# A change to a kernel

A Trainium2 kernel in Tile for eight cores. Each change is traced through the code before it is run; then its result is given, and at the end why.

## The inputs

From the reference program:

~~~python
D_MODEL = 1024
BATCH = 1
SEQ = 256
DEPTH = 2
EPS = 1e-6
SB_HEADS = 8
SB_HEAD_DIM = D_MODEL // 16
SB_WIDTH = SB_HEADS * SB_HEAD_DIM
SB_BLOCK = 128
GLA_HEADS = 4
GLA_DV = D_MODEL // 8
GLA_DK = GLA_DV // 2
GLA_KW = GLA_HEADS * GLA_DK
GLA_VW = GLA_HEADS * GLA_DV
GLA_GATE_RANK = 16
GLA_GATE_NORM = 16.0
GLA_CHUNK = 64
AB_SPLITS = [SB_WIDTH, 2 * SB_WIDTH, 3 * SB_WIDTH,
             3 * SB_WIDTH + GLA_KW, 3 * SB_WIDTH + 2 * GLA_KW,
             3 * SB_WIDTH + 2 * GLA_KW + GLA_VW,
             3 * SB_WIDTH + 2 * GLA_KW + 2 * GLA_VW]
AB_IN = 3 * SB_WIDTH + 2 * GLA_KW + 2 * GLA_VW + GLA_GATE_RANK
AB_MIX = SB_WIDTH + GLA_VW
SGU_WIDTH = 2 * D_MODEL
SGU_GROUPS = 8
SGU_GROUP_DIM = SGU_WIDTH // SGU_GROUPS
SGU_CHUNK = 128
PEER_HEADS = 8
PEER_TOPK = 16
N_KEYS = 128
N_EXPERTS = N_KEYS * N_KEYS
PEER_QDIM = 256
PEER_QHALF = PEER_QDIM // 2
PEER_TOKEN_BLOCK = 128
kernel_name = "hybrid_sb_gla_sgu_peer"
_drawn_inputs = setup_float32
def setup_float32(seed: int = 0) -> dict:
    key = jax.random.key(0)
    ks = jax.random.split(key, 20)
    n_even = (DEPTH + 1) // 2
    n_odd = DEPTH // 2
    nrm = jax.random.normal
    f32 = jnp.float32
    return {
        "x": nrm(ks[0], (BATCH, SEQ, D_MODEL), f32),
        "norm_mix": 1.0 + 0.02 * nrm(ks[1], (DEPTH, D_MODEL), f32),
        "norm_ffn": 1.0 + 0.02 * nrm(ks[2], (DEPTH, D_MODEL), f32),
        "ab_w_in": nrm(ks[3], (n_even, D_MODEL, AB_IN), f32) * D_MODEL ** -0.5,
        "ab_w_alpha2": nrm(ks[4], (n_even, GLA_GATE_RANK, GLA_KW), f32) * GLA_GATE_RANK ** -0.5,
        "ab_b_alpha2": 0.1 * nrm(ks[5], (n_even, GLA_KW), f32),
        "ab_gla_norm": 1.0 + 0.02 * nrm(ks[6], (n_even, GLA_VW), f32),
        "ab_w_out": nrm(ks[7], (n_even, AB_MIX, D_MODEL), f32) * AB_MIX ** -0.5,
        "c_w_in": nrm(ks[8], (n_odd, D_MODEL, 2 * SGU_WIDTH), f32) * D_MODEL ** -0.5,
        "c_v_norm": 1.0 + 0.02 * nrm(ks[9], (n_odd, SGU_WIDTH), f32),
        "c_w_spatial": nrm(ks[10], (n_odd, SGU_GROUPS, SGU_CHUNK, SGU_CHUNK), f32) * SGU_CHUNK ** -0.5,
        "c_b_spatial": 1.0 + 0.02 * nrm(ks[11], (n_odd, SGU_GROUPS, SGU_CHUNK), f32),
        "c_w_out": nrm(ks[12], (n_odd, SGU_WIDTH, D_MODEL), f32) * SGU_WIDTH ** -0.5,
        "peer_w_q": nrm(ks[13], (DEPTH, D_MODEL, PEER_HEADS * PEER_QDIM), f32) * D_MODEL ** -0.5,
        "peer_subkeys": nrm(ks[14], (DEPTH, PEER_HEADS, 2, N_KEYS, PEER_QHALF), f32) * PEER_QHALF ** -0.5,
        "peer_u": nrm(ks[15], (DEPTH, N_EXPERTS, D_MODEL), f32) * D_MODEL ** -0.5,
        "peer_v": nrm(ks[16], (DEPTH, N_EXPERTS, D_MODEL), f32) * PEER_HEADS ** -0.5,
        "final_norm": 1.0 + 0.02 * nrm(ks[17], (D_MODEL,), f32),
    }
def setup_float32(seed=0):
    import zlib
    import numpy as np
    out = dict(_drawn_inputs(seed))
    spreads = {}
    factors = {}
    for name, (base, spread) in spreads.items():
        noise = np.random.default_rng([zlib.crc32(name.encode()), seed]).standard_normal(out[name].shape)
        drawn = base * np.exp(spread * noise) if base else spread * noise
        out[name] = __import__('jax').numpy.asarray(drawn.astype(out[name].dtype))
    for name, factor in factors.items():
        out[name] = (out[name] * factor).astype(out[name].dtype)
    return out
def setup_inputs():
    return {k: jnp.asarray(v).astype(jnp.bfloat16) for k, v in setup_float32(0).items()}
~~~

## The kernel

This version passes the check below. Parts that the changes do not touch are left out, as marked.

~~~python
import concourse.bass as bass
import concourse.tile as tile
from concourse import mybir
ALL = ("core_a", "core_b", "hbm")
F32 = mybir.dt.float32
BF = mybir.dt.bfloat16
U16 = mybir.dt.uint16
U32 = mybir.dt.uint32
I32 = mybir.dt.int32
AF = mybir.ActivationFunctionType
OP = mybir.AluOpType
AX = mybir.AxisListType
GROUPS = [list(range(8))]
EPS = 1e-6
NEG = -3.0e38
def input_shard_spec():
    quad = ("core_a", "core_b")
    return {
        "peer_w_q": (None, None, ALL),
        "peer_subkeys": (None, ALL, None, None, None),
        "peer_u": (None, ALL, None),
        "peer_v": (None, ALL, None),
# ... lines 23 to 33 left out
PMASK = 0xFFFFFF00
FR = mybir.dt.float32r
def kernel(tc, ins, outs):
# ... lines 37 to 40 left out
    with ExitStack() as ctx:
        cp = ctx.enter_context(tc.sbuf_pool(name="const", bufs=1))
        wk = ctx.enter_context(tc.sbuf_pool(name="work", bufs=1))
        big = ctx.enter_context(tc.sbuf_pool(name="big", bufs=36))
        ps = ctx.enter_context(tc.psum_pool(name="ps", bufs=4))
        pt = ctx.enter_context(tc.psum_pool(name="pt", bufs=2))
        py = ctx.enter_context(tc.psum_pool(name="py", bufs=2))
        ctx.enter_context(tc.manual_schedule(engines={mybir.EngineType.SP, mybir.EngineType.PE}))
        def psum(shape, dt=F32):
            return ps.tile(shape, dt, name="pg")
        def warm(n):
            t = py.tile([128, 128], F32, name="yp")
            for _ in range(n):
                nc.tensor.matmul(t[:], lhsT=ident[:], rhs=ident[:], start=True, stop=True)
        def lnexp():
            nc.scalar.preload_act_table_set("natural_log_exp_and_others")
        gst = cp.tile([32, 128], BF, name="gst")
        nc.scalar.dma_start(out=gst[0:16, :], in_=ins["norm_mix"].rearrange("l (j c) -> (l j) c", c=128))
        nc.scalar.dma_start(out=gst[16:32, :], in_=ins["norm_ffn"].rearrange("l (j c) -> (l j) c", c=128))
        xt = wk.tile([128, 2, 1024], BF, name="yrecv")
# ... lines 61 to 63 left out
        winb = wk.tile([128, 8, 576], BF, name="winb")
        win = cp.tile([128, 8, 576], FR, name="win")
# ... lines 66 to 68 left out
        pieces = [
            (320, 64, pid * 64 + 2560),
            (0, 64, pid * 64),
            (64, 64, g * 64 + 1536),
            (128, 64, pid * 64 + 512),
            (192, 64, g * 64 + 1792),
# ... lines 75 to 84 left out
        xot = cp.tile([128, 2, 128], BF, name="xot")
        nc.sync.dma_start(out=xot[:], in_=xsrc[:, :, bass.ds(pid * 128, 128)])
        wal = cp.tile([16, 64], BF, name="wal")
        nc.sync.dma_start(out=wal[:], in_=ins["ab_w_alpha2"][0])
        vec = cp.tile([128, 3], BF, name="vec")
# ... lines 90 to 94 left out
        wo = cp.tile([128, 8, 128], BF, name="wo")
# ... lines 96 to 98 left out
        def load_u(l, rng):
            for i in rng:
                t = big.tile([128, 1024], BF, name="b")
                nc.sync.dma_start(out=t[:], in_=ins["peer_u"][l, i * 128:(i + 1) * 128, :])
                uraw[l][i] = t
        def load_v(l, rng):
            for i in rng:
                t = big.tile([128, 1024], BF, name="b")
                nc.sync.dma_start(out=t[:], in_=ins["peer_v"][l, i * 128:(i + 1) * 128, :])
                vt[l][i] = t
        def flip_u(l, rng, act_only=False):
            for i in rng:
                tp = pt.tile([128, 1024], BF, name="tr")
                for j in range(8):
                    nc.tensor.transpose(tp[:, j * 128:(j + 1) * 128], uraw[l][i][:, j * 128:(j + 1) * 128], ident[:])
                t = big.tile([128, 8, 128], BF, name="b")
                if i % 3 and not act_only:
                    nc.vector.tensor_copy(t[:], tp[:].rearrange("p (j e) -> p j e", j=8))
                else:
                    nc.scalar.activation(t[:], tp[:].rearrange("p (j e) -> p j e", j=8), AF.Copy)
                uT[l][i] = t
        def hold_loads(ap):
            t = wk.tile([1, 8], ap.dtype, name="hold", bufs=4)
            nc.sync.dma_start(out=t[:], in_=ap)
        def load_route(l):
            sk = wk.tile([128, 2, 128], BF, name="sk")
            nc.sync.dma_start(out=sk[:], in_=ins["peer_subkeys"][l, 0].rearrange("h n d -> n h d"))
            wqb = wk.tile([128, 8, 256], BF, name="wqb")
            nc.sync.dma_start(out=wqb[:], in_=ins["peer_w_q"][l].rearrange("(j p) c -> p j c", p=128))
            return sk, wqb
        raw0 = load_route(0)
        load_u(0, range(13))
        cwb = wk.tile([128, 8, 512], BF, name="winb")
        ident = cp.tile([128, 128], BF, name="ident")
        nc.gpsimd.memset(ident[:], 0.0)
        nc.gpsimd.affine_select(out=ident[:], in_=ident[:], compare_op=OP.not_equal, fill=1.0, base=0,
                                pattern=[[-1, 128]], channel_multiplier=1)
        ones = cp.tile([128, 128], BF, name="ones")
        nc.vector.memset(ones[:], 1.0)
        onesr = cp.tile([128, 128], FR, name="onesr")
        nc.vector.tensor_copy(onesr[:], ones[:])
        onesd = cp.tile([128, 128], BF, name="onesd")
        nc.vector.memset(onesd[:], 1.0 / 1024.0)
        onesv = cp.tile([128, 128], BF, name="onesv")
        nc.vector.memset(onesv[:], 1.0 / 128.0)
        tri = cp.tile([128, 128], BF, name="tri")
        nc.gpsimd.affine_select(out=tri[:], in_=ones[:], compare_op=OP.is_ge, fill=0.0, base=0,
                                pattern=[[-1, 128]], channel_multiplier=1)
        negm = cp.tile([128, 384], BF, name="negm")
        nc.gpsimd.memset(negm[:], -1.0)
        for o in (0, 256):
            nc.gpsimd.affine_select(out=negm[:, o:o + 128], in_=negm[:, o:o + 128], compare_op=OP.is_gt, fill=0.0,
                                    base=0, pattern=[[1, 128]], channel_multiplier=-1)
        biasm = cp.tile([128, 128], BF, name="biasm")
        nc.gpsimd.memset(biasm[:], 0.0)
        nc.gpsimd.affine_select(out=biasm[:], in_=biasm[:], compare_op=OP.is_gt, fill=-1.0e30, base=0,
                                pattern=[[1, 128]], channel_multiplier=-1)
        cmf = cp.tile([128, 128], BF, name="cmf")
        nc.gpsimd.affine_select(out=cmf[:], in_=ones[:], compare_op=OP.is_ge, fill=0.0, base=0,
                                pattern=[[1, 128]], channel_multiplier=-1)
        nc.gpsimd.memset(cmf[0:64, 64:128], 0.0)
        epst = cp.tile([128, 1], F32, name="epst")
        nc.vector.memset(epst[:], EPS)
        scT = wk.tile([128, 2, 128], BF, name="scT")
        nc.vector.memset(scT[:], 0.0)
        k2 = wk.tile([128, 3, 64], BF, name="k2")
        nc.vector.memset(k2[:], 0.0)
        def rstd_from(dst, src, scale):
            nc.scalar.activation(dst, src, AF.Ln, bias=epst[0:dst.shape[0], 0:1], scale=scale)
            nc.scalar.activation(dst, dst, AF.Exp, scale=-0.5)
        def rstd_small(ms, scale):
            y = wk.tile([128, 2], F32, name="ny", bufs=2)
            rstd_from(y[:], ms, scale)
            return y
        ss = wk.tile([128, 2], F32, name="ss")
        ta = wk.tile([128, 4, 256], F32, name="o1")
        tb = wk.tile([128, 4, 256], F32, name="o2")
        td = wk.tile([128, 4, 256], F32, name="sq")
        te = wk.tile([128, 1024], F32, name="ws", bufs=2)
        qn, kn, gn, la_a = (ta[:, k] for k in range(4))
        la_m, bc, eb, en = (tb[:, k] for k in range(4))
        kd, rg, eg, scanm = (td[:, k] for k in range(4))
        za = te[:, 0:384]
        S32 = te[:, 384:768].rearrange("p (c d) -> p c d", c=3)
        nc.vector.memset(scanm[:], 1.0)
        for c in range(4):
            nc.vector.memset(scanm[:, c * 64:c * 64 + 1], 0.0)
        junk = wk.tile([128, 1024], BF, name="ws", bufs=2)
        rs0 = wk.tile([128, 2], F32, name="rs0")
        xg = wk.tile([128, 8, 258], FR, name="xall")[:, :, 0:256]
        for i in range(2):
            nc.scalar.activation(junk[:], xt[:, i], AF.Square, accum_out=ss[:, i:i + 1])
        rstd_from(rs0[:], ss[:], 1.0 / 1024.0)
        with tc.manual_schedule(engines={mybir.EngineType.DVE}):
            gp = pt.tile([128, 1024], BF, name="tr")
            nc.tensor.transpose(gp[:, 0:32], gst[:], ident[0:32, 0:32])
            gains = cp.tile([128, 32], F32, name="gains")
            nc.vector.tensor_copy(gains[:], gp[:, 0:32])
            for i in range(2):
                tp = pt.tile([128, 1024], BF, name="tr")
                for j in range(8):
                    nc.tensor.transpose(tp[:, j * 128:(j + 1) * 128], xt[:, i, j * 128:(j + 1) * 128], ident[:])
                nc.vector.tensor_tensor(xg[:, :, i * 128:(i + 1) * 128], tp[:].rearrange("p (j t) -> p j t", j=8),
                                        gains[:, 0:8].unsqueeze(2).to_broadcast([128, 8, 128]), OP.mult)
            warm(12)
            diag = wk.tile([128, 2, 128], FR, name="diag")
            for i in range(2):
                nc.vector.tensor_scalar(diag[:, i], ident[:], rs0[:, i:i + 1], None, OP.mult)
        vecf = cp.tile([128, 3], F32, name="vecf")
        nc.vector.tensor_copy(vecf[:], vec[:])
        rbp = py.tile([128, 256], F32, name="yp")
        nc.tensor.matmul(rbp[:], lhsT=onesr[:], rhs=diag[:].rearrange("p i t -> p (i t)"), start=True, stop=True)
        rb0 = wk.tile([128, 256], F32, name="rstd")
        nc.scalar.activation(rb0[:], rbp[:], AF.Copy)
        for k, (o, n, s) in enumerate(pieces):
            if k % 2:
                nc.gpsimd.tensor_copy(win[:, :, o:o + n], winb[:, :, o:o + n])
            else:
                nc.scalar.activation(win[:, :, o:o + n], winb[:, :, o:o + n], AF.Copy)
        def proj(m):
            p = psum([128, 256])
            for j in range(8):
                nc.tensor.matmul(p[:], lhsT=win[:, j, m * 128:(m + 1) * 128], rhs=xg[:, j, :], start=j == 0, stop=j == 7)
            return p
        H = slice(64, 128)
        qT = wk.tile([128, 256], BF, name="qT")
        kT = wk.tile([128, 256], BF, name="kT")
        alr = wk.tile([16, 256], BF, name="alr")
        vtok = wk.tile([128, 2, 192], BF, name="vtok")
        pC = proj(2)
        nc.vector.tensor_tensor(alr[:], pC[0:16], rb0[0:16], OP.mult)
        pA = proj(0)
        laps = pt.tile([128, 256], F32, name="tr")
        nc.tensor.matmul(laps[H, :], lhsT=wal[:], rhs=alr[:], start=True, stop=True)
        nc.scalar.activation(la_a[H], laps[H, :], AF.Abs, bias=vecf[H, 0:1])
        nc.scalar.activation(la_a[H], la_a[H], AF.Exp, scale=-1.0)
        nc.scalar.activation(la_a[H], la_a[H], AF.Ln, bias=1.0)
        nc.vector.tensor_scalar(la_m[H], laps[H, :], vecf[H, 0:1], 0.0, OP.add, OP.min)
        nc.vector.scalar_tensor_tensor(qT[0:64], pA[0:64], 0.125, rb0[0:64], OP.mult, OP.mult)
        pB = proj(1)
        nc.vector.tensor_tensor(kT[0:64], pB[0:64], rb0[0:64], OP.mult)
        nc.vector.tensor_tensor(la_m[H], la_m[H], la_a[H], OP.subtract)
        nc.vector.tensor_tensor_scan(bc[H], scanm[H], la_m[H], 0.0, OP.mult, OP.add)
        nc.scalar.activation(en[H], bc[H], AF.Exp, scale=-1.0 / 16.0)
        nc.scalar.activation(eb[H], bc[H], AF.Exp, scale=1.0 / 16.0)
        pV = psum([128, 2, 256])
        for j in range(8):
            nc.tensor.matmul(pV[:, 0], lhsT=xg[:, j, 0:128], rhs=win[:, j, 320:576], start=j == 0, stop=j == 7)
        zp = psum([128, 384])
        nc.tensor.matmul(zp[:, 0:256], lhsT=kT[0:64, 0:128], rhs=qT[0:64, :], start=True, stop=True)
        nc.tensor.matmul(zp[:, 256:384], lhsT=kT[0:64, 128:256], rhs=qT[0:64, 128:256], start=True, stop=True)
        for j in range(8):
            nc.tensor.matmul(pV[:, 1], lhsT=xg[:, j, 128:256], rhs=win[:, j, 320:576], start=j == 0, stop=j == 7)
        nc.scalar.activation(za[:], zp[:], AF.Abs)
        nc.scalar.activation(za[:], za[:], AF.Exp, scale=-1.0)
        nc.scalar.activation(za[:], za[:], AF.Ln, bias=1.0)
        nc.vector.tensor_tensor(kn[H], pB[H], rb0[H], OP.mult)
        nc.vector.scalar_tensor_tensor(qn[H], pA[H], 0.125, rb0[H], OP.mult, OP.mult)
        nc.vector.tensor_tensor(kT[H], kn[H], en[H], OP.mult)
        nc.vector.tensor_tensor(qT[H], qn[H], eb[H], OP.mult)
        nls = wk.tile([128, 384], BF, name="nls")
        nc.vector.scalar_tensor_tensor(za[:], zp[:], 0.0, za[:], OP.max, OP.add)
        nc.vector.tensor_tensor(nls[:], za[:], negm[:], OP.mult)
        for i in range(2):
            nc.scalar.activation(vtok[:, i], pV[:, i, 64:256], AF.Copy, scale=rs0[:, i:i + 1])
        cmask = cp.tile([128, 2, 128], U16, name="cmask")
        for i in range(2):
            nc.vector.tensor_copy(cmask[:, i], cmf[:])
        k2p = pt.tile([128, 1024], BF, name="tr")
        for i in range(2):
            nc.tensor.transpose(k2p[:, i * 64:(i + 1) * 64], kT[H, i * 128:(i + 1) * 128], ident[H, 64:128])
        for c in range(3):
            r = slice((c % 2) * 64, (c % 2) * 64 + 64)
            nc.vector.tensor_copy(k2[r, c], k2p[r, (c // 2) * 64:(c // 2) * 64 + 64])
        gsc = psum([128, 2, 128])
        for i in range(2):
            nc.tensor.matmul(gsc[:, i], lhsT=kT[H, i * 128:(i + 1) * 128], rhs=qT[H, i * 128:(i + 1) * 128],
                             start=True, stop=True)
        nc.vector.copy_predicated(scT[:], cmask[:], gsc[:])
        kvp = py.tile([128, 3, 128], F32, name="yp")
        for c in range(3):
            nc.tensor.matmul(kvp[H, c], lhsT=k2[:, c], rhs=vtok[:, c // 2, 64:192], start=True, stop=True)
        Sb = wk.tile([128, 3, 128], BF, name="Sb")
        dec = [eb[H, c * 64 + 63:c * 64 + 64] for c in range(3)]
        nc.vector.tensor_copy(S32[H, 0], kvp[H, 0])
        nc.scalar.activation(Sb[H, 0], kvp[H, 0], AF.Copy, scale=dec[0])
        for c in (1, 2):
            nc.vector.scalar_tensor_tensor(S32[H, c], S32[H, c - 1], dec[c - 1], kvp[H, c], OP.mult, OP.add)
            nc.scalar.activation(Sb[H, c], S32[H, c], AF.Copy, scale=dec[c])
        sp = psum([128, 384])
        nc.tensor.matmul(sp[:, 0:256], lhsT=kT[0:64, 0:128], rhs=qT[0:64, :], start=True, stop=False)
        nc.tensor.matmul(sp[:, 0:256], lhsT=tri[:], rhs=nls[:, 0:256], start=False, stop=False)
        nc.tensor.matmul(sp[:, 128:256], lhsT=ones[:], rhs=nls[:, 256:384], start=False, stop=False)
        nc.tensor.matmul(sp[:, 0:128], lhsT=ident[:], rhs=biasm[:], start=False, stop=True)
        nc.tensor.matmul(sp[:, 256:384], lhsT=kT[0:64, 128:256], rhs=qT[0:64, 128:256], start=True, stop=False)
        nc.tensor.matmul(sp[:, 256:384], lhsT=tri[:], rhs=nls[:, 256:384], start=False, stop=False)
        nc.tensor.matmul(sp[:, 256:384], lhsT=ident[:], rhs=biasm[:], start=False, stop=True)
        at = wk.tile([128, 384], BF, name="at")
        nc.scalar.activation(at[:], sp[:], AF.Exp)
        mixT = wk.tile([128, 256], FR, name="mixT")
        og = psum([128, 256])
        for i in range(2):
            nc.tensor.matmul(og[:, i * 128:(i + 1) * 128], lhsT=vtok[:, i, 64:192], rhs=scT[:, i], start=True, stop=False)
            for c in (2 * i, 2 * i + 1):
                if c:
                    nc.tensor.matmul(og[:, c * 64:(c + 1) * 64], lhsT=Sb[H, c - 1], rhs=qT[H, c * 64:(c + 1) * 64],
                                     start=False, stop=c % 2 == 1)
        osq = wk.tile([128, 256], BF, name="osq")
        nc.scalar.activation(osq[:], og[:], AF.Square)
        osb = py.tile([128, 256], F32, name="yp")
        nc.tensor.matmul(osb[0:64, :], lhsT=vtok[:, 0, 0:64], rhs=at[:, 0:256], start=True, stop=False)
        nc.tensor.matmul(osb[0:64, 128:256], lhsT=vtok[:, 1, 0:64], rhs=at[:, 256:384], start=False, stop=True)
        msq = pt.tile([128, 256], F32, name="tr")
        nc.tensor.matmul(msq[:], lhsT=onesv[:], rhs=osq[:], start=True, stop=True)
        rstd_from(rg[H], msq[H, :], 1.0)
        nc.vector.tensor_tensor(gn[H], pC[H], rb0[H], OP.mult)
        nc.scalar.activation(eg[H], gn[H], AF.Abs)
        nc.scalar.activation(eg[H], eg[H], AF.Exp, scale=-1.0)
        nc.scalar.activation(eg[H], eg[H], AF.Ln, bias=1.0)
        nc.vector.scalar_tensor_tensor(eg[H], gn[H], 0.0, eg[H], OP.min, OP.subtract)
        nc.scalar.activation(eg[H], eg[H], AF.Exp)
        nc.gpsimd.tensor_tensor(eg[H], eg[H], gn[H], OP.mult)
        nc.vector.scalar_tensor_tensor(eg[H], og[H], vecf[H, 1:2], eg[H], OP.mult, OP.mult)
        nc.vector.tensor_tensor(mixT[H], eg[H], rg[H], OP.mult)
        nc.scalar.activation(mixT[0:64], osb[0:64], AF.Copy)
        wor = wk.tile([128, 8, 128], FR, name="ysend")
        nc.gpsimd.tensor_copy(wor[:], wo[:])
        def allgather(dst, src, pattern="R p f -> S p R f"):
            with tc.collective(replica_groups=GROUPS, shared_outs=[dst], sems=1) as cc:
                (recv,) = cc.sems
                inc = cc.remote_dma_broadcast_einops(dst, src, remote_sem=recv, repeat=pattern)
                cc.wait_inc(recv, inc, acquire=[dst])
        def alltoall(dst, src, pattern="R p S f -> S p R f"):
            with tc.collective(replica_groups=GROUPS, shared_outs=[dst], sems=1) as cc:
                (recv,) = cc.sems
                inc = cc.remote_dma_broadcast_einops(dst, src, remote_sem=recv, rearrange=pattern)
                cc.wait_inc(recv, inc, acquire=[dst])
        def share():
            sqo = wk.tile([128, 256], BF, name="sqo")
            with tc.manual_schedule(engines={mybir.EngineType.Activation}):
                nc.scalar.activation(sqo[:], xown, AF.Square)
                lnexp()
            mt = py.tile([128, 2], F32, name="yp")
            for i in range(2):
                nc.tensor.matmul(mt[:, i:i + 1], lhsT=sqo[:, i * 128:(i + 1) * 128], rhs=onesd[:, 0:1], start=True, stop=True)
            nc.vector.tensor_copy(xpay[:, 256:258].bitcast(F32), mt[:])
            xall = wk.tile([128, 8, 258], FR, name="xall")
            allgather(xall[:], xpay[:])
            return xall
        def stats(xall):
            ms = wk.tile([128, 2], F32, name="ms")
            nc.vector.tensor_reduce(ms[:], xall[:, :, 256:258].bitcast(F32).rearrange("p r i -> p i r"), AX.X, OP.add)
            rt = rstd_small(ms[:], 1.0)
            diag = wk.tile([128, 2, 128], FR, name="diag")
            for i in range(2):
                nc.vector.tensor_scalar(diag[:, i], ident[:], rt[:, i:i + 1], None, OP.mult)
            return rt, diag
        def spread(diag):
            rbp = py.tile([128, 256], F32, name="yp")
            nc.tensor.matmul(rbp[:], lhsT=onesr[:], rhs=diag[:].rearrange("p i t -> p (i t)"), start=True, stop=True)
            return rbp
        mixall = wk.tile([128, 8, 256], FR, name="A")
        allgather(mixall[:], mixT[:])
        xo_ps = pt.tile([128, 1024], BF, name="tr")
        for i in range(2):
            nc.tensor.transpose(xo_ps[:, i * 128:(i + 1) * 128], xot[:, i], ident[:])
        xpay = cp.tile([128, 258], FR, name="xown")
# ... lines 366 to 373 left out
        iota = cp.tile([128, 128], U32, name="iota")
        nc.gpsimd.iota(iota[:], pattern=[[1, 128]], base=0, channel_multiplier=0)
        code = cp.tile([128, 112], U32, name="code")
        nc.gpsimd.iota(code[:, 0:64], pattern=[[1, 64]], base=0, channel_multiplier=0)
        nc.gpsimd.iota(code[:, 64:112], pattern=[[16, 12], [1, 4]], base=64, channel_multiplier=0)
        iota16 = cp.tile([128, 16, 16], BF, name="iota16")
        nc.gpsimd.iota(iota16[:], pattern=[[1, 16], [0, 16]], base=0, channel_multiplier=0,
                       allow_small_or_imprecise_dtypes=True)
        iotar = cp.tile([128, 128, 8], BF, name="iotar")
        nc.gpsimd.iota(iotar[:], pattern=[[1, 128], [0, 8]], base=0, channel_multiplier=0,
                       allow_small_or_imprecise_dtypes=True)
        def route_weights(l, raw):
            sk, wqb = raw
            tp = pt.tile([128, 1024], BF, name="tr")
            for h in range(2):
                nc.tensor.transpose(tp[:, h * 128:(h + 1) * 128], sk[:, h], ident[:])
            skT = wk.tile([128, 256], FR, name="skT")
            nc.vector.tensor_copy(skT[:], tp[:, 0:256])
            wq = wk.tile([128, 8, 256], FR, name="wq")
            for j in range(8):
                nc.scalar.activation(wq[:, j], wqb[:, j], AF.Copy, scale=gains[:, 16 + 8 * l + j:17 + 8 * l + j])
            return skT, wq
        def peer(l, xall, skT, wq, mid=None, fill=None, on_sel=None, on_y=None):
            rt, diag = stats(xall)
            xgb = wk.tile([128, 4, 256], F32, name="ysend")
            qp = psum([128, 2, 256])
            qb = wk.tile([128, 2, 256], FR, name="qb")
# ... lines 401 to 407 left out
            rb = wk.tile([128, 256], F32, name="rstd")
# ... lines 409 to 411 left out
            h = wk.tile([128, 8, 256], BF, name="hT")
# ... lines 413 to 417 left out
            emb = wk.tile([128, 2, 2, 128], F32, name="o1")
            val = wk.tile([128, 2, 2, 16], F32, name="val")
            rep = wk.tile([128, 2, 2, 128], F32, name="o2")
# ... lines 421 to 430 left out
            A = wk.tile([128, 16, 256], BF, name="A")
            def act(i):
                p = psum([128, 2, 256])
                for k in range(2):
                    for j in range(8):
                        nc.tensor.matmul(p[:, k], lhsT=uT[l][i + k][:, j], rhs=h[:, j], start=j == 0, stop=j == 7)
                nc.scalar.activation(A[:, i:i + 2], p[:], AF.Gelu)
            cand = wk.tile([128, 2, 112], F32, name="ws", bufs=2)
            crep = wk.tile([128, 2, 112], F32, name="ws", bufs=2)
            best = wk.tile([128, 2, 16], F32, name="best")
            sel = wk.tile([128, 2, 3, 16], BF, name="sel")
            nb = wk.tile([128, 2], F32, name="nb")
            es = wk.tile([128, 2], F32, name="es")
            ex = wk.tile([128, 2, 16], F32, name="ex")
            den = wk.tile([128, 2, 16], F32, name="den")
            rth = wk.tile([128, 2], F32, name="rth")
            ab = wk.tile([128, 2, 2, 16], U32, name="ab")
            fi = wk.tile([128, 2, 2, 16], U32, name="fi")
            abf = wk.tile([128, 2, 2, 16], BF, name="abf")
            fif = wk.tile([128, 2, 2, 16], BF, name="fif")
            dec = wk.tile([128, 4, 16, 16], BF, name="sq")
# ... lines 452 to 505 left out
            tp = pt.tile([128, 1024], BF, name="tr")
# ... lines 507 to 509 left out
            ssend = wk.tile([16, 8, 3, 32], BF, name="ssend")
            nc.vector.tensor_copy(ssend[:], tp[0:16, 0:768].rearrange("p (v s t) -> p s v t", v=3, s=8))
            rsel = wk.tile([128, 3, 32], BF, name="rsel")
# ... lines 513 to 519 left out
            for hf in range(2):
                o1 = wk.tile([128, 2, 128, 8], BF, name="o1")
                o2 = wk.tile([128, 2, 128, 8], BF, name="o2")
                for e in range(2):
                    t8 = slice(hf * 16 + e * 8, hf * 16 + e * 8 + 8)
                    def bcast(v):
                        return rsel[:, v, t8].unsqueeze(1).to_broadcast([128, 128, 8])
                    nc.vector.tensor_tensor(o2[:, e], iotar[:], bcast(1), OP.is_equal)
                    nc.vector.tensor_tensor(o1[:, e], iotar[:], bcast(0), OP.is_equal)
                    nc.vector.tensor_tensor(o1[:, e], o1[:, e], bcast(2), OP.mult)
                ws = wk.tile([128, 8, 16, 16], BF, name="ws", bufs=2)
# ... lines 531 to 535 left out
                wr = wk.tile([128, 8, 16, 16], BF, name="wr", bufs=2)
# ... lines 537 to 542 left out
            ysend = wk.tile([128, 2, 8, 128], BF, name="ysend")
            yr = wk.tile([128, 2, 8, 128], BF, name="yrecv")
            xv = xown.rearrange("p (r h t) -> p h r t", r=8, h=2)
            for hf in range(2):
# ... lines 547 to 550 left out
                for d4 in range(2):
                    yp = py.tile([128, 4, 128], F32, name="yp")
# ... lines 553 to 571 left out
        flip_u(0, (3, 4))
        warm(8)
        flip_u(0, (5,))
        warm(6)
        flip_u(0, (6,))
        cw = cp.tile([128, 8, 512], FR, name="win")
        cwo = cp.tile([128, 16, 128], BF, name="cwo")
        wsp = cp.tile([128, 128], BF, name="wsp")
        bsp = cp.tile([1, 128], BF, name="bsp")
        vnb = cp.tile([128, 256], BF, name="vnb")
        wspT = cp.tile([128, 128], BF, name="wspT")
        csrc = ins["c_w_in"][0].rearrange("(j p) c -> p j c", p=128)
        hold_loads(mixall[0:1, 0, 0:8].bitcast(F32))
        load_u(0, range(13, 16))
        hold_loads(xall[0:1, 0, 0:8].bitcast(F32))
        load_v(0, range(16))
        nc.sync.dma_start(out=wsp[:], in_=ins["c_w_spatial"][0, 0])
        nc.sync.dma_start(out=bsp[:], in_=ins["c_b_spatial"][0, 0:1, :])
        nc.sync.dma_start(out=vnb[:], in_=ins["c_v_norm"][0:1, :].to_broadcast([128, 256]))
        nc.sync.dma_start(out=cwb[:, :, 256:512], in_=csrc[:, :, bass.ds(pid * 256 + 2048, 256)])
        nc.sync.dma_start(out=cwb[:, :, 0:256], in_=csrc[:, :, bass.ds(pid * 256, 256)])
        def late_u1(yr):
            hold_loads(yr[0:1, 0, 0, 0:8])
            load_u(1, range(14, 16))
        nxt = {"raw": load_route(1)}
        nc.sync.dma_start(out=cwo[:], in_=ins["c_w_out"][0].rearrange("(k p) c -> p k c", p=128))
        def prep_c(last):
            hold_loads(last[0:1, 0, 0, 0:8])
            load_u(1, range(14))
            for j in range(8):
                nc.scalar.activation(cw[:, j, 256:512], cwb[:, j, 256:512], AF.Copy, scale=gains[:, 8 + j:9 + j])
            for j in range(8):
                nc.scalar.activation(cw[:, j, 0:256], cwb[:, j, 0:256], AF.Copy, scale=gains[:, 8 + j:9 + j])
            tp = pt.tile([128, 1024], BF, name="tr")
            nc.tensor.transpose(tp[:, 0:128], wsp[:], ident[:])
            nc.vector.tensor_copy(wspT[:], tp[:, 0:128])
            nc.gpsimd.affine_select(out=wspT[:], in_=wspT[:], compare_op=OP.is_ge, fill=0.0, base=0,
                                    pattern=[[1, 128]], channel_multiplier=-1)
# ... lines 610 to 621 left out
        rt, diag = stats(xall)
# ... lines 623 to 626 left out
        rbp = spread(diag)
        rb = wk.tile([128, 256], F32, name="rstd")
        nc.scalar.activation(rb[:], rbp[:], AF.Copy)
        vf = wk.tile([128, 2, 256], F32, name="ysend")
        vg = wk.tile([128, 2, 256], BF, name="vg")
        vsq = wk.tile([128, 2, 256], F32, name="qb")
        vss = wk.tile([128, 2], F32, name="vss")
        un = wk.tile([128, 2, 256], F32, name="o1")
        ug = wk.tile([128, 2, 256], BF, name="o2")
        with tc.manual_schedule(engines={mybir.EngineType.Activation}):
# ... lines 637 to 640 left out
            vsa = wk.tile([128, 8, 2], F32, name="vsa")
# ... lines 642 to 646 left out
        rv = wk.tile([128, 2], F32, name="rv")
        nc.vector.tensor_reduce(rv[:], vsa[:].rearrange("p r i -> p i r"), AX.X, OP.add)
        rv = rstd_small(rv[:], 1.0 / 2048.0)
        wn = wk.tile([128, 2, 128], BF, name="wn")
# ... lines 651 to 658 left out
        zt = wk.tile([128, 2, 256], BF, name="zt")
        for m in range(2):
            nc.vector.tensor_tensor(zt[:, m], mx[:, m], ug[:, m], OP.mult)
        zall = wk.tile([128, 8, 512], BF, name="A")
# ... lines 663 to 675 left out
        load_v(1, range(12))
        def late_v1(rsel):
            hold_loads(rsel[0:1, 0, 0:8])
            load_v(1, range(12, 16))
        peer(1, xall, *rw, on_sel=late_v1)
        xb = wk.tile([128, 130], F32, name="xb")
        sqo = wk.tile([128, 256], BF, name="sqo")
        with tc.manual_schedule(engines={mybir.EngineType.Activation}):
# ... lines 684 to 686 left out
        mt = py.tile([128, 2], F32, name="yp")
# ... lines 688 to 690 left out
        xf = wk.tile([128, 8, 130], F32, name="A")
        allgather(xf[:], xb[:])
        warm(22)
        ms = wk.tile([128, 2], F32, name="ms")
        nc.vector.tensor_reduce(ms[:], xf[:, :, 128:130].rearrange("p r i -> p i r"), AX.X, OP.add)
        rf = rstd_small(ms[:], 1.0)
        ot = wk.tile([128, 2, 1024], BF, name="yrecv")
        odst = out[0].rearrange("(i p) d -> p i d", p=128)
        for i in (1, 0):
            tp = pt.tile([128, 1024], BF, name="tr")
# ... lines 701 to 708 left out
~~~

## The check

Each version is built for the chip and then run in the instruction-level simulator with its race detector on. The run must end, and the outputs must be finite and agree with the reference within bounds. A version can fail by a data race, a semaphore race, a deadlock, NaN or inf, wrong values, a read of memory that it has not written, or a refusal by the build. The simulator fills memory that was never written with NaN and refuses most reads of bytes that still belong to an earlier tile. Tile gives a tile its slot at its first write; tiles of one tag take their slots in the order in which the code first writes them, while other ready work may be reordered; a deadlock over slots is found when the kernel is built. The race detector takes semaphore waits and drains, with what follows from them, as order. Queue order serves between TensorE's matmuls and transposes, except in the row-tile case below; on another engine it does not order a compute instruction's write after an earlier compute instruction's read, whatever the distance. It also counts as data races, when nothing orders them, two engines on one PSUM bank and 32-partition quadrant, reads included; two matmuls from different row tiles of one tiling mode into one bank and quadrant; and two Pool instructions in which different Q7 cores both read or both write the same 16 partitions, the cores being counted from each operand's start partition. A wait on an engine's compute instruction covers its earlier compute instructions. Most reads of SBUF or PSUM bytes last written under another tensor's name are refused, padding included.

## Change 1, to the kernel above

~~~diff
--- before.py
+++ after.py
@@ -127,7 +127,7 @@
             nc.sync.dma_start(out=wqb[:], in_=ins["peer_w_q"][l].rearrange("(j p) c -> p j c", p=128))
             return sk, wqb
         raw0 = load_route(0)
-        load_u(0, range(13))
+        load_u(0, range(11))
         cwb = wk.tile([128, 8, 512], BF, name="winb")
         ident = cp.tile([128, 128], BF, name="ident")
         nc.gpsimd.memset(ident[:], 0.0)
@@ -159,10 +159,14 @@
         nc.gpsimd.memset(cmf[0:64, 64:128], 0.0)
         epst = cp.tile([128, 1], F32, name="epst")
         nc.vector.memset(epst[:], EPS)
-        scT = wk.tile([128, 2, 128], BF, name="scT")
-        nc.vector.memset(scT[:], 0.0)
-        k2 = wk.tile([128, 3, 64], BF, name="k2")
-        nc.vector.memset(k2[:], 0.0)
+        scT = wk.tile([128, 2, 128], FR, name="scT")
+        nc.vector.tensor_scalar(scT[:].rearrange("p i t -> p (i t)"), negm[:, 0:256], 0.0, None, OP.mult)
+        k2 = wk.tile([128, 3, 64], FR, name="k2")
+        nc.vector.tensor_scalar(k2[:].rearrange("p c d -> p (c d)"), negm[:, 0:192], 0.0, None, OP.mult)
+        tmpr = wk.tile([128, 2, 128], FR, name="qb")
+        identr, trir = tmpr[:, 0], tmpr[:, 1]
+        nc.gpsimd.tensor_copy(identr, ident[:])
+        nc.gpsimd.tensor_copy(trir, tri[:])
         def rstd_from(dst, src, scale):
             nc.scalar.activation(dst, src, AF.Ln, bias=epst[0:dst.shape[0], 0:1], scale=scale)
             nc.scalar.activation(dst, dst, AF.Exp, scale=-0.5)
@@ -170,6 +174,8 @@
             y = wk.tile([128, 2], F32, name="ny", bufs=2)
             rstd_from(y[:], ms, scale)
             return y
+        H = slice(64, 128)
+        L = slice(0, 64)
         ss = wk.tile([128, 2], F32, name="ss")
         ta = wk.tile([128, 4, 256], F32, name="o1")
         tb = wk.tile([128, 4, 256], F32, name="o2")
@@ -177,7 +183,7 @@
         te = wk.tile([128, 1024], F32, name="ws", bufs=2)
         qn, kn, gn, la_a = (ta[:, k] for k in range(4))
         la_m, bc, eb, en = (tb[:, k] for k in range(4))
-        kd, rg, eg, scanm = (td[:, k] for k in range(4))
+        rg, eg, scanm = (td[:, k] for k in (1, 2, 3))
         za = te[:, 0:384]
         S32 = te[:, 384:768].rearrange("p (c d) -> p c d", c=3)
         nc.vector.memset(scanm[:], 1.0)
@@ -186,142 +192,144 @@
         junk = wk.tile([128, 1024], BF, name="ws", bufs=2)
         rs0 = wk.tile([128, 2], F32, name="rs0")
         xg = wk.tile([128, 8, 258], FR, name="xall")[:, :, 0:256]
-        for i in range(2):
-            nc.scalar.activation(junk[:], xt[:, i], AF.Square, accum_out=ss[:, i:i + 1])
-        rstd_from(rs0[:], ss[:], 1.0 / 1024.0)
-        with tc.manual_schedule(engines={mybir.EngineType.DVE}):
-            gp = pt.tile([128, 1024], BF, name="tr")
-            nc.tensor.transpose(gp[:, 0:32], gst[:], ident[0:32, 0:32])
-            gains = cp.tile([128, 32], F32, name="gains")
-            nc.vector.tensor_copy(gains[:], gp[:, 0:32])
-            for i in range(2):
-                tp = pt.tile([128, 1024], BF, name="tr")
-                for j in range(8):
-                    nc.tensor.transpose(tp[:, j * 128:(j + 1) * 128], xt[:, i, j * 128:(j + 1) * 128], ident[:])
-                nc.vector.tensor_tensor(xg[:, :, i * 128:(i + 1) * 128], tp[:].rearrange("p (j t) -> p j t", j=8),
-                                        gains[:, 0:8].unsqueeze(2).to_broadcast([128, 8, 128]), OP.mult)
-            warm(12)
-            diag = wk.tile([128, 2, 128], FR, name="diag")
-            for i in range(2):
-                nc.vector.tensor_scalar(diag[:, i], ident[:], rs0[:, i:i + 1], None, OP.mult)
+        qT = wk.tile([128, 256], FR, name="qT")
+        kT = wk.tile([128, 256], FR, name="kT")
+        alr = wk.tile([16, 256], BF, name="alr")
+        vtok = wk.tile([128, 2, 192], FR, name="vtok")
+        nls = wk.tile([128, 384], FR, name="nls")
+        Sb = wk.tile([128, 3, 128], FR, name="Sb")
+        at = wk.tile([128, 384], FR, name="at")
+        mixT = wk.tile([128, 256], FR, name="mixT")
+        osq = wk.tile([128, 256], BF, name="osq")
+        wor = wk.tile([128, 8, 128], FR, name="ysend")
+        gains = cp.tile([128, 32], F32, name="gains")
         vecf = cp.tile([128, 3], F32, name="vecf")
-        nc.vector.tensor_copy(vecf[:], vec[:])
-        rbp = py.tile([128, 256], F32, name="yp")
-        nc.tensor.matmul(rbp[:], lhsT=onesr[:], rhs=diag[:].rearrange("p i t -> p (i t)"), start=True, stop=True)
         rb0 = wk.tile([128, 256], F32, name="rstd")
-        nc.scalar.activation(rb0[:], rbp[:], AF.Copy)
-        for k, (o, n, s) in enumerate(pieces):
-            if k % 2:
-                nc.gpsimd.tensor_copy(win[:, :, o:o + n], winb[:, :, o:o + n])
-            else:
-                nc.scalar.activation(win[:, :, o:o + n], winb[:, :, o:o + n], AF.Copy)
+        diag = wk.tile([128, 2, 128], FR, name="diag")
         def proj(m):
             p = psum([128, 256])
             for j in range(8):
                 nc.tensor.matmul(p[:], lhsT=win[:, j, m * 128:(m + 1) * 128], rhs=xg[:, j, :], start=j == 0, stop=j == 7)
             return p
-        H = slice(64, 128)
-        qT = wk.tile([128, 256], BF, name="qT")
-        kT = wk.tile([128, 256], BF, name="kT")
-        alr = wk.tile([16, 256], BF, name="alr")
-        vtok = wk.tile([128, 2, 192], BF, name="vtok")
-        pC = proj(2)
-        nc.vector.tensor_tensor(alr[:], pC[0:16], rb0[0:16], OP.mult)
-        pA = proj(0)
-        laps = pt.tile([128, 256], F32, name="tr")
-        nc.tensor.matmul(laps[H, :], lhsT=wal[:], rhs=alr[:], start=True, stop=True)
-        nc.scalar.activation(la_a[H], laps[H, :], AF.Abs, bias=vecf[H, 0:1])
-        nc.scalar.activation(la_a[H], la_a[H], AF.Exp, scale=-1.0)
-        nc.scalar.activation(la_a[H], la_a[H], AF.Ln, bias=1.0)
-        nc.vector.tensor_scalar(la_m[H], laps[H, :], vecf[H, 0:1], 0.0, OP.add, OP.min)
-        nc.vector.scalar_tensor_tensor(qT[0:64], pA[0:64], 0.125, rb0[0:64], OP.mult, OP.mult)
-        pB = proj(1)
-        nc.vector.tensor_tensor(kT[0:64], pB[0:64], rb0[0:64], OP.mult)
-        nc.vector.tensor_tensor(la_m[H], la_m[H], la_a[H], OP.subtract)
-        nc.vector.tensor_tensor_scan(bc[H], scanm[H], la_m[H], 0.0, OP.mult, OP.add)
-        nc.scalar.activation(en[H], bc[H], AF.Exp, scale=-1.0 / 16.0)
-        nc.scalar.activation(eb[H], bc[H], AF.Exp, scale=1.0 / 16.0)
-        pV = psum([128, 2, 256])
-        for j in range(8):
-            nc.tensor.matmul(pV[:, 0], lhsT=xg[:, j, 0:128], rhs=win[:, j, 320:576], start=j == 0, stop=j == 7)
-        zp = psum([128, 384])
-        nc.tensor.matmul(zp[:, 0:256], lhsT=kT[0:64, 0:128], rhs=qT[0:64, :], start=True, stop=True)
-        nc.tensor.matmul(zp[:, 256:384], lhsT=kT[0:64, 128:256], rhs=qT[0:64, 128:256], start=True, stop=True)
-        for j in range(8):
-            nc.tensor.matmul(pV[:, 1], lhsT=xg[:, j, 128:256], rhs=win[:, j, 320:576], start=j == 0, stop=j == 7)
-        nc.scalar.activation(za[:], zp[:], AF.Abs)
-        nc.scalar.activation(za[:], za[:], AF.Exp, scale=-1.0)
-        nc.scalar.activation(za[:], za[:], AF.Ln, bias=1.0)
-        nc.vector.tensor_tensor(kn[H], pB[H], rb0[H], OP.mult)
-        nc.vector.scalar_tensor_tensor(qn[H], pA[H], 0.125, rb0[H], OP.mult, OP.mult)
-        nc.vector.tensor_tensor(kT[H], kn[H], en[H], OP.mult)
-        nc.vector.tensor_tensor(qT[H], qn[H], eb[H], OP.mult)
-        nls = wk.tile([128, 384], BF, name="nls")
-        nc.vector.scalar_tensor_tensor(za[:], zp[:], 0.0, za[:], OP.max, OP.add)
-        nc.vector.tensor_tensor(nls[:], za[:], negm[:], OP.mult)
-        for i in range(2):
-            nc.scalar.activation(vtok[:, i], pV[:, i, 64:256], AF.Copy, scale=rs0[:, i:i + 1])
-        cmask = cp.tile([128, 2, 128], U16, name="cmask")
-        for i in range(2):
-            nc.vector.tensor_copy(cmask[:, i], cmf[:])
-        k2p = pt.tile([128, 1024], BF, name="tr")
-        for i in range(2):
-            nc.tensor.transpose(k2p[:, i * 64:(i + 1) * 64], kT[H, i * 128:(i + 1) * 128], ident[H, 64:128])
-        for c in range(3):
-            r = slice((c % 2) * 64, (c % 2) * 64 + 64)
-            nc.vector.tensor_copy(k2[r, c], k2p[r, (c // 2) * 64:(c // 2) * 64 + 64])
-        gsc = psum([128, 2, 128])
-        for i in range(2):
-            nc.tensor.matmul(gsc[:, i], lhsT=kT[H, i * 128:(i + 1) * 128], rhs=qT[H, i * 128:(i + 1) * 128],
-                             start=True, stop=True)
-        nc.vector.copy_predicated(scT[:], cmask[:], gsc[:])
-        kvp = py.tile([128, 3, 128], F32, name="yp")
-        for c in range(3):
-            nc.tensor.matmul(kvp[H, c], lhsT=k2[:, c], rhs=vtok[:, c // 2, 64:192], start=True, stop=True)
-        Sb = wk.tile([128, 3, 128], BF, name="Sb")
-        dec = [eb[H, c * 64 + 63:c * 64 + 64] for c in range(3)]
-        nc.vector.tensor_copy(S32[H, 0], kvp[H, 0])
-        nc.scalar.activation(Sb[H, 0], kvp[H, 0], AF.Copy, scale=dec[0])
-        for c in (1, 2):
-            nc.vector.scalar_tensor_tensor(S32[H, c], S32[H, c - 1], dec[c - 1], kvp[H, c], OP.mult, OP.add)
-            nc.scalar.activation(Sb[H, c], S32[H, c], AF.Copy, scale=dec[c])
-        sp = psum([128, 384])
-        nc.tensor.matmul(sp[:, 0:256], lhsT=kT[0:64, 0:128], rhs=qT[0:64, :], start=True, stop=False)
-        nc.tensor.matmul(sp[:, 0:256], lhsT=tri[:], rhs=nls[:, 0:256], start=False, stop=False)
-        nc.tensor.matmul(sp[:, 128:256], lhsT=ones[:], rhs=nls[:, 256:384], start=False, stop=False)
-        nc.tensor.matmul(sp[:, 0:128], lhsT=ident[:], rhs=biasm[:], start=False, stop=True)
-        nc.tensor.matmul(sp[:, 256:384], lhsT=kT[0:64, 128:256], rhs=qT[0:64, 128:256], start=True, stop=False)
-        nc.tensor.matmul(sp[:, 256:384], lhsT=tri[:], rhs=nls[:, 256:384], start=False, stop=False)
-        nc.tensor.matmul(sp[:, 256:384], lhsT=ident[:], rhs=biasm[:], start=False, stop=True)
-        at = wk.tile([128, 384], BF, name="at")
-        nc.scalar.activation(at[:], sp[:], AF.Exp)
-        mixT = wk.tile([128, 256], FR, name="mixT")
-        og = psum([128, 256])
-        for i in range(2):
-            nc.tensor.matmul(og[:, i * 128:(i + 1) * 128], lhsT=vtok[:, i, 64:192], rhs=scT[:, i], start=True, stop=False)
-            for c in (2 * i, 2 * i + 1):
-                if c:
-                    nc.tensor.matmul(og[:, c * 64:(c + 1) * 64], lhsT=Sb[H, c - 1], rhs=qT[H, c * 64:(c + 1) * 64],
-                                     start=False, stop=c % 2 == 1)
-        osq = wk.tile([128, 256], BF, name="osq")
-        nc.scalar.activation(osq[:], og[:], AF.Square)
-        osb = py.tile([128, 256], F32, name="yp")
-        nc.tensor.matmul(osb[0:64, :], lhsT=vtok[:, 0, 0:64], rhs=at[:, 0:256], start=True, stop=False)
-        nc.tensor.matmul(osb[0:64, 128:256], lhsT=vtok[:, 1, 0:64], rhs=at[:, 256:384], start=False, stop=True)
-        msq = pt.tile([128, 256], F32, name="tr")
-        nc.tensor.matmul(msq[:], lhsT=onesv[:], rhs=osq[:], start=True, stop=True)
-        rstd_from(rg[H], msq[H, :], 1.0)
-        nc.vector.tensor_tensor(gn[H], pC[H], rb0[H], OP.mult)
-        nc.scalar.activation(eg[H], gn[H], AF.Abs)
-        nc.scalar.activation(eg[H], eg[H], AF.Exp, scale=-1.0)
-        nc.scalar.activation(eg[H], eg[H], AF.Ln, bias=1.0)
-        nc.vector.scalar_tensor_tensor(eg[H], gn[H], 0.0, eg[H], OP.min, OP.subtract)
-        nc.scalar.activation(eg[H], eg[H], AF.Exp)
-        nc.gpsimd.tensor_tensor(eg[H], eg[H], gn[H], OP.mult)
-        nc.vector.scalar_tensor_tensor(eg[H], og[H], vecf[H, 1:2], eg[H], OP.mult, OP.mult)
-        nc.vector.tensor_tensor(mixT[H], eg[H], rg[H], OP.mult)
-        nc.scalar.activation(mixT[0:64], osb[0:64], AF.Copy)
-        wor = wk.tile([128, 8, 128], FR, name="ysend")
+        def cast(k, eng):
+            o, n, _ = pieces[k]
+            if eng is nc.scalar:
+                nc.scalar.activation(win[:, :, o:o + n], winb[:, :, o:o + n], AF.Copy)
+            else:
+                eng.tensor_copy(win[:, :, o:o + n], winb[:, :, o:o + n])
+        with tc.manual_schedule(engines={mybir.EngineType.DVE, mybir.EngineType.Activation}):
+            V, A_, T = nc.vector, nc.scalar.activation, nc.tensor.matmul
+            warm(14)
+            A_(junk[:], xt[:, 0], AF.Square, accum_out=ss[:, 0:1])
+            A_(junk[:], xt[:, 1], AF.Square, accum_out=ss[:, 1:2])
+            gp = pt.tile([128, 1024], BF, name="tr")
+            nc.tensor.transpose(gp[:, 0:32], gst[:], ident[0:32, 0:32])
+            V.tensor_copy(gains[:], gp[:, 0:32])
+            for i in range(2):
+                tp = pt.tile([128, 1024], BF, name="tr")
+                for j in range(8):
+                    nc.tensor.transpose(tp[:, j * 128:(j + 1) * 128], xt[:, i, j * 128:(j + 1) * 128], ident[:])
+                V.tensor_tensor(xg[:, :, i * 128:(i + 1) * 128], tp[:].rearrange("p (j t) -> p j t", j=8),
+                                gains[:, 0:8].unsqueeze(2).to_broadcast([128, 8, 128]), OP.mult)
+            cast(0, nc.scalar)
+            rstd_from(rs0[:], ss[:], 1.0 / 1024.0)
+            for k in range(1, 8):
+                if k != 2:
+                    cast(k, nc.gpsimd)
+            cast(2, nc.scalar)
+            warm(12)
+            for i in range(2):
+                V.tensor_scalar(diag[:, i], ident[:], rs0[:, i:i + 1], None, OP.mult)
+            pC = proj(2)
+            rbp = py.tile([128, 256], F32, name="yp")
+            T(rbp[:], lhsT=onesr[:], rhs=diag[:].rearrange("p i t -> p (i t)"), start=True, stop=True)
+            A_(rb0[:], rbp[:], AF.Copy)
+            pA = proj(0)
+            V.tensor_tensor(alr[:], pC[0:16], rb0[0:16], OP.mult)
+            V.tensor_tensor(gn[H], pC[H], rb0[H], OP.mult)
+            V.tensor_copy(vecf[:], vec[:])
+            laps = pt.tile([128, 256], F32, name="tr")
+            T(laps[H, :], lhsT=wal[:], rhs=alr[:], start=True, stop=True)
+            pB = proj(1)
+            A_(la_a[H], laps[H, :], AF.Abs, bias=vecf[H, 0:1])
+            A_(la_a[H], la_a[H], AF.Exp, scale=-1.0)
+            A_(la_a[H], la_a[H], AF.Ln, bias=1.0)
+            V.scalar_tensor_tensor(qT[L], pA[L], 0.125, rb0[L], OP.mult, OP.mult)
+            V.tensor_scalar(la_m[H], laps[H, :], vecf[H, 0:1], 0.0, OP.add, OP.min)
+            V.scalar_tensor_tensor(qn[H], pA[H], 0.125, rb0[H], OP.mult, OP.mult)
+            V.tensor_tensor(kT[L], pB[L], rb0[L], OP.mult)
+            V.tensor_tensor(la_m[H], la_m[H], la_a[H], OP.subtract)
+            V.tensor_tensor_scan(bc[H], scanm[H], la_m[H], 0.0, OP.mult, OP.add)
+            zp = psum([128, 384])
+            pV = psum([128, 2, 256])
+            T(zp[:, 0:256], lhsT=kT[L, 0:128], rhs=qT[L, :], start=True, stop=True)
+            T(zp[:, 256:384], lhsT=kT[L, 128:256], rhs=qT[L, 128:256], start=True, stop=True)
+            for i in range(2):
+                for j in range(8):
+                    T(pV[:, i], lhsT=xg[:, j, i * 128:(i + 1) * 128], rhs=win[:, j, 320:576], start=j == 0, stop=j == 7)
+            A_(za[:], zp[:], AF.Abs)
+            A_(en[H], bc[H], AF.Exp, scale=-1.0 / 16.0)
+            A_(eb[H], bc[H], AF.Exp, scale=1.0 / 16.0)
+            A_(za[:], za[:], AF.Exp, scale=-1.0)
+            A_(za[:], za[:], AF.Ln, bias=1.0)
+            V.tensor_tensor(kn[H], pB[H], rb0[H], OP.mult)
+            V.tensor_tensor(kT[H], kn[H], en[H], OP.mult)
+            V.tensor_tensor(qT[H], qn[H], eb[H], OP.mult)
+            for i in range(2):
+                A_(vtok[:, i], pV[:, i, 64:256], AF.Copy, scale=rs0[:, i:i + 1])
+            k2p = pt.tile([128, 128], F32, name="tr")
+            for i in range(2):
+                T(k2p[:, i * 64:(i + 1) * 64], lhsT=kT[H, i * 128:(i + 1) * 128], rhs=identr[H, 64:128], start=True, stop=True)
+            gsc = psum([128, 2, 128])
+            for i in range(2):
+                T(gsc[:, i], lhsT=kT[H, i * 128:(i + 1) * 128], rhs=qT[H, i * 128:(i + 1) * 128], start=True, stop=True)
+            for c in range(3):
+                r = slice((c % 2) * 64, (c % 2) * 64 + 64)
+                V.tensor_copy(k2[r, c], k2p[r, (c // 2) * 64:(c // 2) * 64 + 64])
+            kvp = py.tile([128, 3, 128], F32, name="yp")
+            for c in range(3):
+                T(kvp[H, c], lhsT=k2[:, c], rhs=vtok[:, c // 2, 64:192], start=True, stop=True)
+            V.scalar_tensor_tensor(za[:], zp[:], 0.0, za[:], OP.max, OP.add)
+            dec = [eb[H, c * 64 + 63:c * 64 + 64] for c in range(3)]
+            A_(Sb[H, 0], kvp[H, 0], AF.Copy, scale=dec[0])
+            V.tensor_copy(S32[H, 0], kvp[H, 0])
+            for c in (1, 2):
+                V.scalar_tensor_tensor(S32[H, c], S32[H, c - 1], dec[c - 1], kvp[H, c], OP.mult, OP.add)
+                A_(Sb[H, c], S32[H, c], AF.Copy, scale=dec[c])
+            V.tensor_tensor(nls[:], za[:], negm[:], OP.mult)
+            V.copy_predicated(scT[:], cmf[:].bitcast(U16).rearrange("p (o t) -> p o t", o=1).to_broadcast([128, 2, 128]), gsc[:])
+            sp = psum([128, 384])
+            T(sp[:, 0:256], lhsT=kT[L, 0:128], rhs=qT[L, :], start=True, stop=False)
+            T(sp[:, 0:128], lhsT=ident[:], rhs=biasm[:], start=False, stop=False)
+            T(sp[:, 256:384], lhsT=kT[L, 128:256], rhs=qT[L, 128:256], start=False, stop=False)
+            T(sp[:, 256:384], lhsT=ident[:], rhs=biasm[:], start=False, stop=False)
+            T(sp[:, 0:256], lhsT=trir, rhs=nls[:, 0:256], start=False, stop=False)
+            T(sp[:, 128:256], lhsT=onesr[:], rhs=nls[:, 256:384], start=False, stop=False)
+            T(sp[:, 256:384], lhsT=trir, rhs=nls[:, 256:384], start=False, stop=True)
+            og = psum([128, 256])
+            for i in range(2):
+                T(og[:, i * 128:(i + 1) * 128], lhsT=vtok[:, i, 64:192], rhs=scT[:, i], start=True, stop=False)
+                for c in (2 * i, 2 * i + 1):
+                    if c:
+                        T(og[:, c * 64:(c + 1) * 64], lhsT=Sb[H, c - 1], rhs=qT[H, c * 64:(c + 1) * 64],
+                          start=False, stop=c % 2 == 1)
+            A_(eg[H], gn[H], AF.Abs)
+            A_(eg[H], eg[H], AF.Exp, scale=-1.0)
+            A_(eg[H], eg[H], AF.Ln, bias=1.0)
+            V.scalar_tensor_tensor(eg[H], gn[H], 0.0, eg[H], OP.min, OP.subtract)
+            A_(at[:], sp[:], AF.Exp)
+            A_(osq[:], og[:], AF.Square)
+            A_(eg[H], eg[H], AF.Exp)
+            osb = py.tile([128, 256], F32, name="yp")
+            T(osb[L, :], lhsT=vtok[:, 0, 0:64], rhs=at[:, 0:256], start=True, stop=False)
+            T(osb[L, 128:256], lhsT=vtok[:, 1, 0:64], rhs=at[:, 256:384], start=False, stop=True)
+            msq = pt.tile([128, 256], F32, name="tr")
+            T(msq[:], lhsT=onesv[:], rhs=osq[:], start=True, stop=True)
+            rstd_from(rg[H], msq[H, :], 1.0)
+            nc.gpsimd.tensor_tensor(gn[H], eg[H], gn[H], OP.mult)
+            V.scalar_tensor_tensor(gn[H], og[H], vecf[H, 1:2], gn[H], OP.mult, OP.mult)
+            V.tensor_copy(mixT[L], osb[L])
+            V.tensor_tensor(mixT[H], gn[H], rg[H], OP.mult)
         nc.gpsimd.tensor_copy(wor[:], wo[:])
         def allgather(dst, src, pattern="R p f -> S p R f"):
             with tc.collective(replica_groups=GROUPS, shared_outs=[dst], sems=1) as cc:
@@ -582,8 +590,9 @@
         wspT = cp.tile([128, 128], BF, name="wspT")
         csrc = ins["c_w_in"][0].rearrange("(j p) c -> p j c", p=128)
         hold_loads(mixall[0:1, 0, 0:8].bitcast(F32))
-        load_u(0, range(13, 16))
+        load_u(0, range(11, 14))
         hold_loads(xall[0:1, 0, 0:8].bitcast(F32))
+        load_u(0, range(14, 16))
         load_v(0, range(16))
         nc.sync.dma_start(out=wsp[:], in_=ins["c_w_spatial"][0, 0])
         nc.sync.dma_start(out=bsp[:], in_=ins["c_b_spatial"][0, 0:1, :])
~~~

### Trace

1. The hunks in order.
 - `load_u(0, range(13))` becomes `range(11)` (SP queue, tag `b`).
 - `scT` and `k2` become FR and are zeroed by `tensor_scalar`. `tmpr` (tag `qb`) holds `identr` and `trir`, both written by Pool.
 - `H` moves up, `L` is new, and `kd` goes.
 - The front end is rewritten under manual order for DVE and Activation. `qT`, `kT`, `vtok`, `nls`, `Sb` and `at` become FR. `k2p` becomes an F32 matmul against `identr`. `cmask` goes. `sp` becomes one group. PSUM tags touched: `pg`, `tr`, `yp`.
 - Late loads split: 11..13 after the `mixall` hold, 14..15 after the `xall` hold.

2. Loads: can an index be missing at a flip? The printed flips before the second load use 3 to 6, all below 11. Indices 11 to 13 come after `hold_loads(mixall...)`, 14 and 15 after `hold_loads(xall...)`, and `xall` depends on PE work traced earlier. The fills inside `peer` and lines 366 to 373 are left out. No printed line gives a cycle.

3. Zeroing: `negm[:, 0:256]` holds -1 or 0, so times 0.0 it gives finite zeros. 256 elements fill `scT` and 192 fill `k2`. Pool writes `negm` earlier under that name. Afterwards `k2` rows 0:64 are overwritten for c=0 and c=2, and rows 64:128 for c=1; the other halves stay zero, as the chunk product needs.

4. `tmpr` shares `qb` with the later `[128, 2, 256]` FR tile, whose first write follows the last `trir` read. Both Pool copies start at partition 0, each core keeping its own partitions. `identr[H, 64:128]` is the lower diagonal block, a 64 by 64 identity, matching `kT[H]`. Closed.

5. Manual order: is there a cross-engine cycle?
 - PE: warm, `gp`, two `tp`, warm, `pC`, `rbp`, `pA`, `laps`, `pB`, `zp`, `pV`, `k2p`, `gsc`, `kvp`, `sp`, `og`, `osb`, `msq`.
 - First trip: DVE writes `gains`, `xg` twice, then `diag`, which needs `rs0` from ACT; ACT has only the two squares, cast 0 and the rstd before it. `rbp` follows, ACT makes `rb0`, DVE makes `alr`, PE makes `laps`.
 - Middle: DVE's `kT[L]` needs `pB`; its `la_m` subtract needs three ACT ops that need only `laps`. ACT's `za` Abs needs `zp`, which needs `kT[L]`. `en` needs the scan, already before it in DVE order. `kT[H]` needs `en`.
 - Last: ACT's `Sb` and DVE's `S32` alternate; `nls` and `scT` precede `sp` and `og` use; `at` and `osq` precede `osb` and `msq`.
 Every edge points forward.

6. PSUM slots. `pg` has four: `pC`, `pA`, `pB`, `zp`. `pV` takes `pC`'s slot, whose readers `alr` and `gn` are already issued on DVE. `gsc` follows `pA`'s release at `qn`. `sp` follows `pB`'s release at `kn`. `og` can take `zp`'s slot after the DVE max on `za`, which does not need `og`. `tr` has two slots: `gp`, `tp`, `tp`, `laps`, `k2p`, `msq`, each predecessor's read being earlier. `yp`: two warm tiles, `rbp`, `kvp`, `osb`; also forward. No slot deadlock.

7. Does `sp` accumulate correctly? `sp[:, 0:256]` has start=True, clearing the whole bank's bits over four quadrants. `sp[:, 256:384]` starts with start=False on clear bits, so it overwrites. The Trainium skill's PSUM page allows exactly this for disjoint columns. Columns 128:256 then receive `trir` and `onesr` terms, 0:128 and 256:384 the bias. Values agree with the old sums.

8. Row tiles: `kT[L]` has K=64 and its partners in `sp` have K=128, another mode. `gsc` and `k2p` use H only, `zp` L only. No pair from two row tiles of one mode meets in a bank.

9. The mask: `cmf[:].bitcast(U16)` turns 1.0 into 0x3F80 and 0 into 0, both right as predicates; the broadcast covers i=0 and i=1. Matmul operand pairs are both FR or both BF throughout; `wal` with `alr` stays BF.

10. Is each FR matmul legal in its place? The earlier FR matmuls printed have K=128, M=128 and outputs from partition 0. New: `T(kvp[H, c], lhsT=k2[:, c], ...)` with M=64 and output from partition 64, thus column tile 64. The old line did this in BF. The Trainium skill's PSUM page says float32r matmuls force col_grp=0xf, all four column strips. Its TensorE page says the column tile comes from the output's start partition, here 64. A tile over all four strips cannot start at strip two: 64 plus 128 columns passes 128. No line removes this conflict; `osb[L]` starts at 0 and `laps[H]` stayed BF, so `kvp[H]` is the only exposed place. It points to a refusal at build, though the skill states no such check outright.

11. Space, since growth is real: `scT` +512, `k2` +384, `qT` and `kT` +1024, `vtok`, `nls`, `Sb`, `at` +768 each (3072), `cmask` -512: +4480 bytes per partition. Printed tags, large ones: `b` 73728, `win` 18432, `winb` 9216, `yrecv` 4096, `wqb` 4096, `sk` 512, `o1`/`o2`/`sq` 12288, `ws` 8192, `xall` 8256, `A` 8192, `ysend` 4096, `wq` 8192, `hT` 4096, `wr` 8192, `cwo` 4096: 175680. The other printed constants come to about 12000 and the other printed work tags about 24600. That is near 212300 of roughly 212992, with left-out tiles not counted. The total cannot be formed exactly; a space refusal is a second, open risk.

12. Moved reads: `gn` is now written at `pC` time and reused in place by Pool and DVE; `mixT[H]` reads it after both. `cast` covers indices 0 to 7; the tail of `pieces` is left out (as is part of `input_shard_spec`), and the remaining columns fit three pieces. Nothing fails here.

13. Weighing: schedule, slots, bits and values trace clean. Two build matters remain, both in one class: the float32r matmul into `kvp[H, c]` at column 64, certain on every schedule if refused, and the tight SBUF sum. Neither is proved by a printed line, so a pass stays possible; the expected first failure is a refusal by the build.

Verdict before the run: the build refuses it (chance of passing: 38 in 100).

### Result

The version passed the check.

## Why change 1 passed

A near version was refused by the build:

~~~text
ValueError: Not enough space for pool "big" with 72 kb per partition, max_allocated=0 in MemoryType.SB. There was 71.4375 kb per partition left
Pool allocated at kernel.py:52
~~~

From that version to this one:

~~~diff
--- before.py
+++ after.py
@@ -164,8 +164,8 @@
         k2 = wk.tile([128, 3, 64], FR, name="k2")
         nc.vector.tensor_scalar(k2[:].rearrange("p c d -> p (c d)"), negm[:, 0:192], 0.0, None, OP.mult)
-        identr = cp.tile([128, 128], FR, name="identr")
-        nc.gpsimd.tensor_copy(identr[:], ident[:])
-        trir = cp.tile([128, 128], FR, name="trir")
-        nc.gpsimd.tensor_copy(trir[:], tri[:])
+        tmpr = wk.tile([128, 2, 128], FR, name="qb")
+        identr, trir = tmpr[:, 0], tmpr[:, 1]
+        nc.gpsimd.tensor_copy(identr, ident[:])
+        nc.gpsimd.tensor_copy(trir, tri[:])
         def rstd_from(dst, src, scale):
             nc.scalar.activation(dst, src, AF.Ln, bias=epst[0:dst.shape[0], 0:1], scale=scale)
@@ -304,7 +304,7 @@
             T(sp[:, 256:384], lhsT=kT[L, 128:256], rhs=qT[L, 128:256], start=False, stop=False)
             T(sp[:, 256:384], lhsT=ident[:], rhs=biasm[:], start=False, stop=False)
-            T(sp[:, 0:256], lhsT=trir[:], rhs=nls[:, 0:256], start=False, stop=False)
+            T(sp[:, 0:256], lhsT=trir, rhs=nls[:, 0:256], start=False, stop=False)
             T(sp[:, 128:256], lhsT=onesr[:], rhs=nls[:, 256:384], start=False, stop=False)
-            T(sp[:, 256:384], lhsT=trir[:], rhs=nls[:, 256:384], start=False, stop=True)
+            T(sp[:, 256:384], lhsT=trir, rhs=nls[:, 256:384], start=False, stop=True)
             og = psum([128, 256])
             for i in range(2):
~~~

The tightest place is SBUF. `big` has `bufs=36` and each `b` tile takes 2,048 bytes per partition, so it needs 73,728 bytes, which is 72 KiB.

The near version kept `identr` and `trir` as two `cp` tiles. Each `[128, 128]` FR tile is 512 bytes per partition, 1,024 together. The message says 71.4375 KiB were left, so `big` was 576 bytes short.

This version writes `tmpr = wk.tile([128, 2, 128], FR, name="qb")`. The tag `qb` already exists for `qb = wk.tile([128, 2, 256], FR, name="qb")` in `peer`, which is 2,048 bytes. Tiles of one tag share slots sized to the largest, so `tmpr` adds nothing. The 1,024 bytes return, and about 448 remain. The limit comes from the message, and the sharing rule from Tile. Removing `cmask` also matters: its 512 bytes exceed that remainder.

The sharing is safe for lifetime too. The last `trir` read is in the `sp` group, and the next `qb` tile is first written later, in `peer`. Tile makes that write wait for the release of `tmpr`. The change's growth elsewhere, 4,480 bytes net of `cmask`, fits in the room the earlier kernel had left. Only the simulator ran; the chip is not run.

The trace in hindsight. Step 10 went wrong. It took "A tile over all four strips cannot start at strip two" as a rule and forecast a refusal. The Trainium skill's PSUM page says float32r matmuls force `col_grp=0xf`, but in describing which `has_written` bits silicon clears: the quadrants written, not that mask. It states no ban on an output starting at partition 64, and the TensorE page derives the column tile from that start. The step itself admitted that no such check is stated, yet the verdict leaned on it.

Step 11's arithmetic holds on recount: +4,480 bytes, 175,680 for the large printed tags, about 12,000 and 24,600 for the rest. It rightly called the total open. It did not say that `tmpr` costs nothing, since its 1,024 bytes fit inside the 2,048 of `qb`; the two `wk.tile` lines show that. Step 4 saw the shared tag and used it only for lifetime. Step 5 is inexact where it says that the three ACT ops need only `laps`: the Abs also reads `vecf[H, 0:1]`, which DVE writes ahead of the subtract, so that edge points forward too. Neither feared fault is in the passing version.

To carry over. When a change widens tiles in a nearly full SBUF, check whether each new scratch tile takes its own bytes or reuses a larger existing tag whose next first write comes after the scratch's last read. Do not turn a page's remark on which bits a matmul clears into a rule on where its output may start.
